# A change to a kernel

A Trainium2 kernel in raw Bass. Each change is traced through the code before it is run; then its result is given, and at the end why.

## The inputs

From the reference program:

~~~python
D_MODEL = 1024
BATCH = 1
SEQ = 512
DEPTH = 2
GLA_HEADS = 4
GLA_DK = 64
GLA_DV = 128
GLA_GATE_RANK = 16
GLA_GATE_TEMP = 16.0
GLA_CHUNK = 64
NSA_HEADS = 8
NSA_KV_GROUPS = 2
NSA_HPG = NSA_HEADS // NSA_KV_GROUPS
NSA_DH = 64
NSA_CMP_BLOCK = 32
NSA_CMP_STRIDE = 16
NSA_CMP_HIDDEN = 128
NSA_SEL_BLOCK = 64
NSA_TOPN = 16
NSA_WINDOW = 512
NSA_QBLOCK = 128
NSA_BRANCHES = 3
SGU_WIDTH = 2 * D_MODEL
SGU_GROUPS = 8
SGU_CHUNK = 128
FFN_HIDDEN = 4 * D_MODEL
NORM_EPS = 1e-6
NEG_BIG = -1e30
POS_BIG = 1e30
EVEN_PROJ_SIZES = (GLA_HEADS * GLA_DK, GLA_HEADS * GLA_DK, GLA_HEADS * GLA_DV, GLA_GATE_RANK, GLA_HEADS * GLA_DV, NSA_HEADS * NSA_DH, NSA_KV_GROUPS * NSA_DH, NSA_KV_GROUPS * NSA_DH, NSA_KV_GROUPS * NSA_DH, NSA_KV_GROUPS * NSA_DH, NSA_KV_GROUPS * NSA_DH, NSA_KV_GROUPS * NSA_DH, NSA_HEADS * NSA_BRANCHES)
EVEN_PROJ_WIDTH = sum(EVEN_PROJ_SIZES)
EVEN_MIX_WIDTH = GLA_HEADS * GLA_DV + NSA_HEADS * NSA_DH
DEPTH_2 = 1
HEAD_DIM = 64
N_HEADS_B = 4
def setup_inputs(seed=0):
    out = dict(first_inputs(seed))
    for name, value in second_inputs(seed + 1).items():
        if name != "x":
            out[name + "_2"] = value
    return out
def setup_inputs(seed=0):
    import zlib
    import numpy as np
    out = dict(_drawn_inputs(seed))
    spreads = {}
    factors = {'nsa_gate_b': 4.701,
     'o_ln_g': 3.8,
     'o_ln_b': 8.0,
     'b_ada_2': 6.216,
     'norm_mix_2': 8.0,
     'norm_ffn_2': 8.0,
     'norm_final_2': 2.781}
    for name, (base, spread) in spreads.items():
        noise = np.random.default_rng([zlib.crc32(name.encode()), seed]).standard_normal(out[name].shape)
        drawn = base * np.exp(spread * noise) if base else spread * noise
        out[name] = jnp.asarray(drawn.astype(out[name].dtype))
    for name, factor in factors.items():
        out[name] = (out[name] * factor).astype(out[name].dtype)
    return out
~~~

## The kernel

This version passes the check below. Parts that the changes do not touch are left out, as marked.

~~~python
from contextlib import ExitStack
import numpy as np
import concourse.bass as bass
from concourse import mybir
F32 = mybir.dt.float32
F32R = mybir.dt.float32r
I32 = mybir.dt.int32
ALU = mybir.AluOpType
ACT = mybir.ActivationFunctionType
AX = mybir.AxisListType
P = 128
SEQ, D = 512, 1024
NT = SEQ // P
# ... lines 14 to 18 left out
GQ, GK, GV, GLR, GR, NQ, KC = 0, 256, 512, 1024, 1040, 1552, 2064
KS, VS, KW, VW, NG = 2320, 2448, 2576, 2704, 2832
GLA_HEADS, CH = 4, 64
RANK = 16
NG_COLS = 24
CMP_N, CMP_STRIDE, CMP_BLOCK = 31, 16, 32
# ... lines 25 to 34 left out
    def link(self, instruction):
        instruction.then_inc(self.semaphore, 1)
        self.n = self.n + 1
        self.engine.wait_ge(self.semaphore, self.n)
    def enter(self, it, links):
        self.base, self.links = self.n, links
        self.n = it * links + self.base
    def leave(self, turns):
        self.n = self.base + turns * self.links
class Stage:
# ... lines 45 to 51 stand in the diff
             ("f1_up0", 6, 2), ("f1_down0", 6, 0), ("f1_up1", 6, 2), ("f1_down1", 6, 0),
             ("f1_up2", 4, 2), ("f1_down2", 4, 0),
             ("s_qk", 8, 2), ("s_v", 4, 2), ("s_small", 1, 1), ("s_upa", 1, 8), ("s_upb", 1, 8),
             ("s_ga", 4, 2), ("s_gb", 4, 2), ("s_out", 4, 0),
             ("g_up0", 12, 2), ("g_down0", 6, 0), ("g_up1", 10, 2), ("g_down1", 5, 0)]
    stages, n, u, done = {}, 0, 0, 0
    for name, count, units in order:
        stages[name] = Stage(n, count, u, done, units or 1)
        n += count
        u += count * units
        done += count * units if units else count + 3
    return stages, n, u
def program(nc, A, out, stop=None):
    S, N_TILES, N_UNITS = plan()
    TWO_PIECES = (S["e_cols"].first + 7, S["e_v"].first + 2, S["e_small"].first)
# ... lines 67 to 80 left out
    with ctx:
# ... lines 82 to 98 left out
        small = sb("small", [P, 64])
# ... lines 100 to 104 left out
        branch_gate = sb("branch_gate", [P, NT, NG_COLS])
# ... lines 106 to 112 left out
        def place(name, shape, at_kb, dt=F32):
            stack = ExitStack()
            if at_kb:
                arena[0] += 1
                stack.enter_context(nc.sbuf_tensor(f"pad{arena[0]}", [P, int(at_kb * KB_)], F32))
            t = stack.enter_context(nc.sbuf_tensor(name, shape, dt))
            stack.close()
            return t
        W_, M_, R_, E_, X_, Y_ = 0, 4, 20, 24, 34, 66
        work = place("work", [P, 2, SEQ], W_)
        m = place("m", [P, NT, D], M_)
# ... lines 124 to 131 left out
        k_s = place("k_s", [P, 2, SEQ], Y_ + 24)
        k_w = place("k_w", [P, 2, SEQ], Y_ + 28)
        x_c = place("x_c", [P, 4, SEQ], Y_ + 32)
# ... lines 135 to 140 stand in the diff
        gla_mask = place("gla_mask", [P, P], Y_ + 59)
        keep = place("keep", [P, SEQ], Y_ + 60)
        cmp_hid = place("cmp_hid", [P, 4, 32], Y_ + 62)
# ... lines 144 to 150 stand in the diff
        state = place("state", [P, 2, 8, P], M_ + 8)
        state_flat = place("state_flat", [P, 2, SEQ], M_ + 8)
        gn_inv = place("gn_inv", [P, 2, SEQ], M_ + 12)
        w_gate = place("w_gate", [P, 256], R_)
        gate_rows = place("gate_rows", [P, NG_COLS], R_ + 1)
        cmp_pos = place("cmp_pos", [P, 2, 16], R_ + 1.25)
# ... lines 157 to 159 left out
        prob = place("prob", [P, 2, 1280], E_)
        prob_n = place("prob_n", [P, 2, 1152], E_)
# ... lines 162 to 166 left out
        w_s = place("w_s", [P, 8, P], E_)
# ... lines 168 to 175 left out
        bias_near = place("bias_near", [P, SLOTS, 256], W_)
# ... lines 177 to 186 left out
        ps = ctx.enter_context(nc.psum_tensor("ps", [P, 8, 512], F32))
        ps_flat = ps[:, :, :].rearrange("p b c -> p (b c)")
        def sem(name):
            return ctx.enter_context(nc.semaphore(name))
        w_loaded = [sem("w_loaded_even"), sem("w_loaded_odd")]
        w_hi_ready, w_lo_ready = sem("w_hi_ready"), sem("w_lo_ready")
# ... lines 193 to 223 stand in the diff
        w_e, w_eo = rows(A["e_w_in"][0]), rows(A["e_w_out"][0])
        w_f1, w_f2 = [rows(A["ffn_w1"][l]) for l in range(2)], [rows(A["ffn_w2"][l]) for l in range(2)]
        w_o, w_oo = rows(A["o_w_in"][0]), rows(A["o_w_out"][0])
# ... lines 227 to 233 left out
        PASSES = ["e_out", "f0_down0", "f0_down1", "f0_down2", "o_out", "f1_down0", "f1_down1",
                  "f1_down2", "s_out", "g_down0", "g_down1"]
        order = ["E", "F0", "O", "F1", "S", "G"]
        last = order.index(stop) if stop else 5
        def runs(phase):
            return order.index(phase) <= last
# ... lines 240 to 280 left out
        def _(sp):
            def load(n, slot, pieces):
                if not isinstance(n, int) or n >= 2:
                    sp.wait_ge(w_lo_ready, n - 1)
                for dst, src in pieces:
                    sp.dma_start(dst, src).then_inc(w_loaded[slot], 16)
# ... lines 287 to 292 left out
            def load_listed(name, w, cols):
                for i, c in enumerate(cols):
                    s = (S[name].first + i) % 2
                    load(S[name].first + i, s, [(by8(w_raw, s), w[:, :, c:c + 256])])
            def load_rows(name, w, first_chunk):
# ... lines 298 to 301 left out
                tiles(sp, st, body)
            def load_pairs(name, w, first_block):
                st = S[name]
                with sp.Fori(0, st.count // 2) as it:
# ... lines 306 to 308 left out
            def row(src):
                sp.dma_start(row_gain[:, :], src.partition_broadcast(P)).then_inc(rows_loaded, 16)
            sp.dma_start(h[:, :, :], A["x"][0].rearrange("(t p) d -> p t d", p=P)).then_inc(x_loaded, 16)
            load_listed("e_cols", w_e, [GQ, GK, GR, GR + 256, NQ, NQ + 256, KC])
            two = [(S["e_cols"].first + 7, KS, KW), (S["e_v"].first + 2, VS, VW)]
            def load_two(n, a, b):
                s = n % 2
                load(n, s, [(by8(w_raw, s)[:, :, 0:P], w_e[:, :, a:a + P]),
                            (by8(w_raw, s)[:, :, P:2 * P], w_e[:, :, b:b + P])])
# ... lines 318 to 331 stand in the diff
            if runs("F0"):
                load_cols("f0_up0", w_f1[0], 0)
            def mlp_loads(l, rows_before, h_before, src):
                load_rows(f"f{l}_down0", w_f2[l], 0)
                sp.wait_ge(h_ready, h_before)
                row(src)
# ... lines 338 to 343 left out
            if runs("O"):
                load_cols("o_u", w_o, 0)
                sp.wait_ge(h_ready, 8)
                sp.dma_start(b_s_row[:, :, :].rearrange("p g t -> p (g t)"),
# ... lines 348 to 350 left out
                sp.wait_ge(y_ready, 16)
# ... lines 352 to 375 left out
            for t in range(NT):
                sp.wait_ge(final_done, t + 1)
                sp.dma_start(out[0].rearrange("(t p) d -> p t d", p=P)[:, t, :],
                             (m if runs("G") else h)[:, t, :]).then_inc(stored, 16)
            sp.wait_ge(stored, 16 * NT)
        @block.gpsimd
        def _(pool):
# ... lines 383 to 395 left out
            nc.gpsimd.memset(ones[:, :], 1.0).then_inc(consts_made, 1)
            n_squares = [0]
            def rstds(count):
                for _ in range(count):
# ... lines 400 to 403 left out
                    chain.link(nc.gpsimd.tensor_scalar(ss[:, c:c + 1], ss[:, c:c + 1], EPS, None, ALU.add))
# ... lines 405 to 407 left out
            chain.link(nc.gpsimd.affine_select(out=gla_mask[:, :], in_=gla_mask[:, :], compare_op=ALU.is_ge, fill=0.0,
                                               base=0, pattern=[[1, P]], channel_multiplier=-1))
            chain.link(nc.gpsimd.affine_select(out=gla_mask[:, CH:P], in_=gla_mask[:, CH:P], compare_op=ALU.is_ge,
# ... lines 411 to 423 stand in the diff
                if cc:
                    pool.wait_ge(ada_mm, cc)
                for k in range(DK):
# ... lines 427 to 432 left out
            def ada_use(k):
# ... lines 434 to 440 left out
                add = nc.gpsimd.tensor_tensor(ada_acc[:, :], ada_acc[:, :], ada_w[:, s, :], ALU.add)
                chain.link(add)
                if k == DK - 1:
                    pool.sem_inc(ada_sum, 1)
            if runs("F0"):
                pool.wait_ge(c_ready, 1)
# ... lines 447 to 449 left out
            if runs("O"):
# ... lines 451 to 454 left out
                last_.then_inc(s_masks, 1)
                for t in range(NT):
                    pool.wait_ge(ln_stat, t + 1)
                    chain.link(nc.gpsimd.tensor_scalar(mv[:, t, 1:2], mv[:, t, 1:2], EPS, None, ALU.add))
                    nc.gpsimd.tensor_tensor(mv[:, t, 1:2], mv[:, t, 1:2], neg_half[:, 0:1],
                                            ALU.pow).then_inc(ln_rstd, 1)
# ... lines 461 to 464 left out
            if runs("S"):
                pool.wait_ge(mm_done, S["s_v"].done)
                nc.gpsimd.iota(dist_i[:, :], pattern=[[-1, SEQ]], base=SEQ - P, channel_multiplier=1)\
                    .then_inc(f_made, 1)
                pool.wait_ge(f_made, 2)
# ... lines 470 to 473 left out
                nc.gpsimd.affine_select(out=far_neg[:, 0, :], in_=far_neg[:, 0, :], compare_op=ALU.is_ge, fill=NEG,
                                        base=DILATED[0][0] - (SEQ - P), pattern=[[1, SEQ]],
                                        channel_multiplier=-1).then_inc(f_made, 1)
# ... lines 477 to 480 left out
        def _(act):
            chain = Chain(act, act_chain)
            def split_hi(n, slot, arrived, used):
                act.wait_ge(w_loaded[slot], arrived)
                if not isinstance(used, int) or used > 0:
                    act.wait_ge(mm_done, used)
                nc.scalar.activation(w_hi[:, slot, :], w_raw[:, slot, :], ACT.Copy).then_inc(w_hi_ready, 1)
            def split_next(st, i, q, it):
                n = st.first + q + 1
                if isinstance(i, int) and st.first + i + 1 >= N_TILES:
                    return
                if isinstance(i, int) and isinstance(it, int):
                    n = st.first + i + 1
                    split_hi(n, n % 2, loaded(n), i * st.per + st.done)
                else:
                    split_hi(i + (st.first + 1), n % 2, it * (loaded(n + 2) - loaded(n)) + loaded(n),
                             i * st.per + st.done)
            def unit_wait(st, i, f, per=2):
                act.wait_ge(mm_done, i * per + (st.done + f + 1))
# ... lines 500 to 509 left out
            def splits(name):
                tiles(act, S[name], lambda i, q, it: split_next(S[name], i, q, it))
# ... lines 512 to 517 left out
            def transposed_hi(p):
                for k in range(DK):
                    if p < 4:
                        act.wait_ge(xt_done, DK * p + k + 1)
                        src, gain = ps[:, k, :], col_gain[:, p, k:k + 1]
                        nc.scalar.activation(x_hi[:, k, :], src, ACT.Copy, scale=gain).then_inc(x_hi_ready, 1)
                    else:
                        act.wait_ge(xt_value, DK * (p - 4) + k + 1)
                        nc.scalar.activation(x_hi[:, k, :], work[:, k % 2, :], ACT.Copy).then_inc(x_hi_ready, 1)
            def bank_pair(t):
                return ps_flat[:, t * 1024:(t + 1) * 1024]
            def post(pass_no, e, partial, h_before, p):
                for t in range(NT):
                    if partial:
                        act.wait_ge(m_added, m_adds[pass_no] + t + 1)
                    else:
                        act.wait_ge(mm_done, sum_done(pass_no, t))
                        chain.link(nc.scalar.activation(m[:, t, :], bank_pair(t), ACT.Copy))
                    square_m(t, e + t, m[:, t, :], bank_pair(t)).then_inc(squares, 1)
                for t in range(NT):
                    act.wait_ge(h_ready, h_before + t + 1)
                    square_m(t, e + NT + t, h[:, t, :], m[:, t, :]).then_inc(squares, 1)
            def copy_sum(pass_no):
                for t in range(NT):
                    act.wait_ge(mm_done, sum_done(pass_no, t))
                    nc.scalar.activation(m[:, t, :], bank_pair(t), ACT.Copy).then_inc(acc_free, 1)
            def cload(dst, src, s=consts_loaded):
                act.dma_start(dst, src, allow_slow_non_contiguous=True).then_inc(s, 16)
# ... lines 546 to 563 left out
            for x in range(2):
                for par in range(2):
                    src = A["nsa_cmp_pos"][0, x].rearrange("(a b) d -> b d a", b=2)
# ... lines 567 to 570 left out
            nc.scalar.activation(small[:, 0:1], h[:, 0, 0:1], ACT.Copy).then_inc(bank_free, 4)
            nc.scalar.activation(small[:, 1:2], h[:, 0, 0:1], ACT.Copy).then_inc(ex_done, 2)
            nc.scalar.activation(small[:, 2:3], h[:, 0, 0:1], ACT.Copy).then_inc(pt_done, 2)
# ... lines 574 to 578 left out
            for i in range(8):
                split_next(st, i, 0, i // 2)
                for f in range(2):
                    u, b_ = 2 * i + f, (st.unit + 2 * i + f) % 4
                    act.wait_ge(mm_done, st.done + u + 1)
                    src = ps[:, b_, :]
                    if u < 2 or 8 <= u < 12:
                        o = nc.scalar.activation(e_t[:, u, :], src, ACT.Copy, scale=HD ** -0.5)
                    elif u < 4:
                        o = nc.scalar.activation(e_t[:, u, :], src, ACT.Copy)
                    elif u < 8:
                        o = nc.scalar.activation(e_t[:, u, :], src, ACT.Silu)
                    elif u < 14:
                        x = u - 12
                        for g in range(2):
                            lo = ps[g * HD:(g + 1) * HD, b_, :]
                            nc.scalar.activation(x_c[0:HD, 2 * x + g, :], lo, ACT.Copy)
                            o = nc.scalar.activation(x_c[HD:P, 2 * x + g, 0:SEQ - 1], lo[:, 1:SEQ], ACT.Copy)
                    else:
                        k_dst = k_s if u == 14 else k_w
                        for g in range(2):
                            for half in range(2):
# ... lines 601 to 614 stand in the diff
            nc.scalar.activation(f_row[0:RANK, :], ps[0:RANK, st.unit % 4, :], ACT.Copy).then_inc(bank_free, 1)
            act.wait_ge(mm_done, st.done + 2)
# ... lines 617 to 638 stand in the diff
                chain.link(nc.scalar.activation(t1[:, b_, :], cum[:, b_, :], ACT.Abs))
# ... lines 640 to 645 stand in the diff
                nc.scalar.activation(t1[:, b_, :], cum[:, b_, :], ACT.Exp).then_inc(gla_exp, 1)
                act.wait_ge(gla_ops, 2 * b_ + 1)
# ... lines 648 to 653 stand in the diff
                nc.scalar.activation(k_end_t[:, v % 2, :], ps[:, 6 + v % 2, 0:P], ACT.Copy).then_inc(gla_ket, 1)
                act.wait_ge(gla_o, v + 1)
                nc.scalar.activation(o_gla[:, 2 * b_:2 * b_ + 2, t * P:(t + 1) * P],
                                     ps[:, 4:6, 0:P],
                                     ACT.Copy).then_inc(gla_oe, 1)
# ... lines 659 to 667 left out
            def exps_nsa(kind, U, su, half, t, it):
                s, nk = su % 2, P * (t + 1)
                st_ = att_stat[:, s, :]
                nc.scalar.activation(prob_n[:, s, 0:CMP_N], small_scores(s, CMP_N), ACT.Exp,
                                     bias=st_[:, 3:4])
                nc.scalar.activation(prob_n[:, s, P:P + nk], ps[:, 2 * s, 0:nk], ACT.Exp,
                                     bias=st_[:, 4:5], accum_out=st_[:, 7:8])
                return nc.scalar.activation(prob_n[:, s, P + nk:P + 2 * nk], ps[:, 2 * s + 1, 0:nk], ACT.Exp,
                                            bias=st_[:, 5:6], accum_out=st_[:, 8:9])
            def exps_dil(kind, U, su, half, t, it):
                s, nk, n0 = su % 2, P * (t + 1), P * min(2, t + 1)
                st_ = att_stat[:, s, :]
                nc.scalar.activation(prob[:, s, 0:n0], small_scores(s, n0), ACT.Exp,
                                     bias=st_[:, 4:5], accum_out=st_[:, 7:8])
                nc.scalar.activation(prob[:, s, n0:n0 + nk], ps[:, 2 * s, 0:nk], ACT.Exp,
                                     bias=st_[:, 4:5], accum_out=st_[:, 8:9])
                return nc.scalar.activation(prob[:, s, n0 + nk:n0 + 2 * nk], ps[:, 2 * s + 1, 0:nk], ACT.Exp,
                                            bias=st_[:, 4:5], accum_out=st_[:, 9:10])
            def exps_fox(kind, U, su, half, t, it):
                s, nk = su % 2, P * (t + 1)
                st_ = att_stat[:, s, :]
                return nc.scalar.activation(prob[:, s, 0:nk], ps[:, 2 * s, 0:nk], ACT.Exp,
                                            bias=st_[:, 4:5], accum_out=st_[:, 7:8])
            def attention(kind, exps):
                order_ = list(kind.turns())
                def body(it):
                    def exp_unit(su):
                        half, t, g0 = order_[su]
                        act.wait_ge(mx_done, it * kind.units + (kind.unit + su + 1))
# ... lines 697 to 699 left out
                    for su, (half, t, g0) in enumerate(order_):
                        n = kind.key_tiles(t)
                        for g in range(groups(n)):
                            width = P * min(4, n - 4 * g)
                            act.wait_ge(tr_done, it * kind.groups + (kind.group + g0 + g + 1))
                            nc.scalar.activation(prob_t[:, (g0 + g) % 2, 0:width], ps[:, 5 + (g0 + g) % 2, 0:width],
                                                 ACT.Copy).then_inc(pt_done, 1)
# ... lines 707 to 712 left out
            def mlp_up(l, part):
                st, base = S[f"f{l}_up{part}"], h2_base(f"f{l}_{part}")
                def turn(i, q, it):
                    split_next(st, i, q, it)
                    for f in range(2):
                        unit_wait(st, i, f)
                        act.wait_ge(h2_ready, i * 2 + (base + f + 1))
                        nc.scalar.activation(work[:, f, :], ps[:, bank(st, q, f), :], ACT.Relu).then_inc(bank_free, 1)
# ... lines 721 to 731 left out
            if runs("F0"):
                nc.scalar.activation(c_col[:, :], c_col[:, :], ACT.Silu).then_inc(c_ready, 1)
                mlp_layer(0, 1, 12)
            if runs("O"):
                act.dma_start(w_s[:, :, :], A["o_w_s"][0].rearrange("g t s -> t g s")).then_inc(sgu_loaded, 16)
                transposed_hi(2)
                for half in range(2):
                    act.wait_ge(ws_mm, half + 1)
                    nc.scalar.activation(w_st[:, 4 * half:4 * half + 4, :].rearrange("p g t -> p (g t)"),
                                         ps[:, 4 + half, :], ACT.Copy).then_inc(ws_copied, 1)
# ... lines 742 to 807 left out
            if runs("G"):
                transposed_hi(5)
                for part in range(2):
                    st, base, up_base = S[f"g_up{part}"], h2_base(f"g_{part}"), 12 * part
                    def turn(i, q, it, st=st, base=base, up_base=up_base):
                        split_next(st, i, q, it)
                        for f in range(2):
                            if q == 0:
                                unit_wait(st, i, f)
                                act.wait_ge(h2_ready, it * 2 + (base + f + 1))
                                nc.scalar.activation(work[:, f, :], ps[:, bank(st, q, f), :],
                                                     ACT.Silu).then_inc(bank_free, 1)
                            else:
                                act.wait_ge(up_ready, it * 2 + (up_base + f + 1))
                                act.sem_inc(bank_free, 1)
# ... lines 823 to 826 left out
                for t in range(NT):
                    act.wait_ge(h_ready, 20 + t + 1)
                    square_m(t, 40 + t, h[:, t, :], m[:, t, :]).then_inc(squares, 1)
        @block.vector
        def _(dve):
            chain = Chain(dve, dve_chain)
            def split_lo(n, slot):
                dve.wait_ge(w_hi_ready, n + 1)
                nc.vector.tensor_tensor(w_lo[:, slot, :], w_raw[:, slot, :], w_hi[:, slot, :].bitcast(F32),
                                        ALU.subtract).then_inc(w_lo_ready, 1)
            def split_next(st, i, q):
                if isinstance(i, int) and st.first + i + 1 >= N_TILES:
                    return
                split_lo(i + (st.first + 1), (st.first + q + 1) % 2)
            def splits(name):
                tiles(dve, S[name], lambda i, q, it: split_next(S[name], i, q))
            def taken(st, i, f, per=2):
                dve.wait_ge(bank_free, i * per + (4 + st.unit + f + 1))
# ... lines 845 to 852 left out
            def transposed_lo(p):
# ... lines 854 to 860 left out
                def value(k):
                    dve.wait_ge(xt_done, DK * p + k + 1)
                    nc.vector.tensor_scalar(work[:, k % 2, :], ps[:, k, :], col_gain[:, p, k:k + 1],
                                            col_bias[:, p - 4, k:k + 1], ALU.mult, ALU.add).then_inc(xt_value, 1)
# ... lines 865 to 873 left out
            def post(pass_no, e, partial, row_no):
                if partial:
                    add_sum(pass_no, False)
                dve.wait_ge(rows_loaded, 16 * row_no)
                for t in range(NT):
# ... lines 879 to 882 left out
                    nc.vector.tensor_tensor(h[:, t, :], h[:, t, :], m[:, t, :], ALU.add).then_inc(h_ready, 1)
                normed(e + NT)
            def add_sum(pass_no, free):
                for t in range(NT):
                    dve.wait_ge(mm_done, sum_done(pass_no, t))
                    add = nc.vector.tensor_tensor(m[:, t, :], m[:, t, :], bank_pair(t), ALU.add)
                    add.then_inc(m_added, 1)
# ... lines 890 to 892 left out
            nc.vector.memset(small[:, 16:17], 0.0).then_inc(h2_ready, 2)
            nc.vector.memset(small[:, 17:18], 0.0).then_inc(gate_used, 2)
            nc.vector.memset(small[:, 18:19], 0.0).then_inc(o_done, 2)
            normed(0)
# ... lines 897 to 903 stand in the diff
            nc.vector.tensor_tensor(branch_gate[:, :, :], branch_gate[:, :, :],
                                    gate_rows[:, :].unsqueeze(1).broadcast_to([P, NT, NG_COLS]),
                                    ALU.add).then_inc(gates_added, 1)
            dve.wait_ge(e_masks, 1)
            for b_ in range(2):
# ... lines 909 to 912 left out
                chain.link(nc.vector.tensor_tensor_scan(cum[:, b_, :], keep[:, :], cum[:, b_, :], 0.0,
                                                        ALU.mult, ALU.add))
                dve.sem_inc(gla_log, 1)
                c3 = cum[:, b_, :].rearrange("p (n c) -> p n c", c=CH)
# ... lines 917 to 928 stand in the diff
                    dve.wait_ge(gla_o, v - 1)
                for j in range(2):
                    o = nc.vector.copy_predicated(am[:, v % 2, j, :], gla_mask[:, :].bitcast(I32),
                                                  ps[:, j, 0:P])
                o.then_inc(gla_am, 1)
            chain.link(nc.vector.memset(state[:, :, 0, :], 0.0))
            keep_causal(0)
            for v in range(8):
                b_, t = divmod(v, 4)
                if v + 1 < 8:
                    keep_causal(v + 1)
                dve.wait_ge(gla_ds, v + 1)
                for c in range(2):
                    n = 2 * t + c
                    if n + 1 < 8:
                        chain.link(nc.vector.scalar_tensor_tensor(
                            state[:, b_, n + 1, :], state[:, b_, n, :], chunk_decay[:, b_, n:n + 1],
                            ps[:, 2 + c, 0:P], ALU.mult, ALU.add))
                dve.sem_inc(gla_s, 1)
            def inverse(hd):
# ... lines 949 to 951 left out
                chain.link(nc.vector.tensor_scalar(gn_inv[:, hd % 2, :], ps[:, 6 + hd % 2, :], 1.0 / P, EPS,
                                                   ALU.mult, ALU.add))
# ... lines 954 to 1029 left out
            def attention(kind, maxes, scale, hi, lo, first_block, links):
                order_ = list(kind.turns())
                def body(it):
# ... lines 1033 to 1038 left out
                    def take_out(su):
# ... lines 1040 to 1042 left out
                        src = out_bank(su % 2, half).unsqueeze(1)
# ... lines 1044 to 1228 left out
            if runs("G"):
# ... lines 1230 to 1249 left out
                dve.wait_ge(rows_loaded, 16 * 5)
                for t in range(NT):
                    dve.wait_ge(mm_done, sum_done(10, t))
                    chain.link(nc.vector.tensor_tensor(m[:, t, :], m[:, t, :], bank_pair(t), ALU.add))
                    chain.link(nc.vector.tensor_tensor(m[:, t, :], m[:, t, :], g2_row[:, :], ALU.mult))
                    nc.vector.tensor_tensor(h[:, t, :], h[:, t, :], m[:, t, :], ALU.add).then_inc(h_ready, 1)
# ... lines 1256 to 1260 left out
            else:
                for t in range(NT):
                    dve.wait_ge(h_ready, {"E": 4, "F0": 8, "O": 12, "F1": 16, "S": 20}[stop])
                    nc.vector.memset(small[:, 20 + t:21 + t], 0.0).then_inc(final_done, 1)
        @block.tensor
        def _(pe):
# ... lines 1267 to 1277 left out
            def turned(name, body=None):
                st = S[name]
                def turn(i, q, it):
# ... lines 1281 to 1283 left out
                    for f in range(2):
                        b_ = (st.unit + 2 * q + f) % 4
                        pe.wait_ge(bank_free, i * 2 + (st.unit + f + 1))
# ... lines 1287 to 1290 left out
                        o.then_inc(mm_done, 1)
                tiles(pe, st, turn)
            def straight(name):
                st = S[name]
                def turn(i, q, it):
                    s = (st.first + q) % 2
                    pe.wait_ge(w_lo_ready, i + (st.first + 1))
                    hi, lo = by8(w_hi, s), by8(w_lo, s)
                    for t in range(NT):
                        b_ = (st.unit + 2 * q + t // 2) % 4
                        if t % 2 == 0:
                            pe.wait_ge(bank_free, i * 2 + (st.unit + t // 2 + 1))
                        for k in range(DK):
                            toks = slice(t * P, (t + 1) * P)
                            o = mm3(ps[:, b_, (t % 2) * 256:(t % 2) * 256 + 256], x_hi[:, k, toks], x_lo[:, k, toks],
                                    hi[:, k, :], lo[:, k, :], k == 0, k == DK - 1)
                        if t % 2:
                            o.then_inc(mm_done, 1)
                tiles(pe, st, turn)
            def summed(name, pass_no, a_hi, a_lo, ready=None, base=0):
                st = S[name]
                def turn(i, s, first, last_):
# ... lines 1313 to 1316 left out
                    for t in range(NT):
# ... lines 1318 to 1324 left out
                        if last_ or t == NT - 1:
                            o.then_inc(mm_done, 1)
                for i in range(st.count):
                    turn(i, (st.first + i) % 2, i == 0, i == st.count - 1)
            def all_units(name):
                st = S[name]
                per = 2
                pe.wait_ge(bank_free, 4 + st.unit + st.count * per)
            pe.wait_ge(consts_made, 1)
# ... lines 1334 to 1340 stand in the diff
            pe.wait_ge(bank_free, st.unit + 1)
            hi, lo = by8(w_hi, s), by8(w_lo, s)
            for k in range(DK):
                o = mm3(ps[:, st.unit % 4, :], hi[:, k, 0:P], lo[:, k, 0:P], x_hi[:, k, :], x_lo[:, k, :],
                        k == 0, k == DK - 1)
            o.then_inc(mm_done, 1)
            pe.wait_ge(bank_free, st.unit + 2)
            for t in range(NT):
                toks = slice(t * P, (t + 1) * P)
                for k in range(DK):
# ... lines 1351 to 1374 stand in the diff
                    nc.tensor.matmul(ps[half * HD:(half + 1) * HD, 5, 32 * g:32 * g + CMP_N], cmp_w2[:, 0, :],
                                     cmp_hid[:, g, 0:CMP_N], start=True, stop=True)
            for g in range(2):
                o = nc.tensor.matmul(ps[0:CMP_N, 5, 64 + HD * g:64 + HD * (g + 1)], cmp_hid[:, 2 + g, 0:CMP_N],
# ... lines 1379 to 1385 stand in the diff
                if t == 0:
                    pe.wait_ge(gla_ops, 2 * b_ + 2)
                if v:
# ... lines 1389 to 1397 left out
            for v in range(8):
                b_, t = divmod(v, 4)
# ... lines 1400 to 1658 left out
~~~

## The check

Each version is built for the chip and then run in the instruction-level simulator with its race detector on. The run must end, and the outputs must be finite and agree with the reference within bounds. A version can fail by a data race, a semaphore race, a deadlock, NaN or inf, wrong values, a read of memory that it has not written, or a refusal by the build. The simulator fills memory that was never written with NaN and refuses most reads of bytes that still belong to an earlier tile.

## Change 1, to the kernel above

~~~diff
--- before.py
+++ after.py
@@ -45,7 +45,7 @@
     def __init__(self, first, count, unit, done, per):
         self.first, self.count, self.unit, self.done, self.per = first, count, unit, done, per
 def plan():
-    order = [("e_cols", 8, 2), ("e_v", 3, 2), ("e_small", 1, 2), ("e_out", 4, 0),
+    order = [("e_cols", 8, 2), ("e_small", 1, 2), ("e_v", 3, 2), ("e_out", 4, 0),
              ("f0_up0", 6, 2), ("f0_down0", 6, 0), ("f0_up1", 6, 2), ("f0_down1", 6, 0),
              ("f0_up2", 4, 2), ("f0_down2", 4, 0),
              ("o_u", 8, 2), ("o_v", 8, 2), ("o_out", 8, 0),
@@ -135,6 +135,7 @@
         o_gla = place("o_gla", [P, 4, SEQ], Y_ + 32)
         g_v = place("g_v", [P, NT, 512], Y_ + 40)
         v_sw = place("v_sw", [P, NT, 256], Y_ + 48)
+        cmp_x = place("cmp_x", [P, 2, 8, 2, CMP_N], W_)
         k_end = place("k_end", [P, 2, SEQ], Y_ + 52)
         am = place("am", [P, 2, 2, P], Y_ + 56)
         k_end_t = place("k_end_t", [P, 2, P], Y_ + 58)
@@ -144,7 +145,7 @@
         k_cmp = place("k_cmp", [P, 2, 32], Y_ + 62.5)
         v_cmp = place("v_cmp", [P, 2, HD], Y_ + 62.75)
         cmp_add = place("cmp_add", [P, NT, 32], Y_ + 63.25)
-        cmp_w1 = place("cmp_w1", [P, 2, 16, P], M_)
+        cmp_w1 = [place("cmp_w1_k", [P, 16, P], E_), place("cmp_w1_v", [P, 16, P], M_ + 8)]
         cmp_one = place("cmp_one", [P, NT, 32], Y_ + 59.5)
         cum = place("cum", [P, 2, SEQ], M_)
         t1 = place("t1", [P, 2, SEQ], M_ + 4)
@@ -193,31 +194,28 @@
         mm_done, bank_free = sem("mm_done"), sem("bank_free")
         acc_free, h2_ready = sem("acc_free"), sem("h2_ready")
         x_loaded, consts_loaded = sem("x_loaded"), sem("consts_loaded")
-        e_loaded, s_loaded, rows_loaded, c_loaded = sem("e_loaded"), sem("s_loaded"), sem("rows_loaded"), sem("c_loaded")
+        e_loaded, rows_loaded = sem("e_loaded"), sem("rows_loaded")
         sgu_loaded = sem("sgu_loaded")
         squares, rstd_ready, xs_ready = sem("squares"), sem("rstd_ready"), sem("xs_ready")
         xt_done, x_hi_ready, x_ready, xt_value = sem("xt_done"), sem("x_hi_ready"), sem("x_ready"), sem("xt_value")
         m_added = sem("m_added")
         act_chain, dve_chain, pool_chain = sem("act_chain"), sem("dve_chain"), sem("pool_chain")
-        consts_made, e_evac, e_masks, s_masks = sem("consts_made"), sem("e_evac"), sem("e_masks"), sem("s_masks")
+        consts_made, e_masks, s_masks = sem("consts_made"), sem("e_masks"), sem("s_masks")
         gates_raw, gates_added = sem("gates_raw"), sem("gates_added")
-        cmp_mm, cmp_act, cmp_vec = sem("cmp_mm"), sem("cmp_act"), sem("cmp_vec")
+        cmp_mm, cmp_act = sem("cmp_mm"), sem("cmp_act")
         gla_mm, gla_pre, gla_log, gla_exp, gla_ops = sem("gla_mm"), sem("gla_pre"), sem("gla_log"), sem("gla_exp"), sem("gla_ops")
         gla_a, gla_am, gla_ket, gla_ds, gla_s, gla_o, gla_oe = (sem(x) for x in (
             "gla_a", "gla_am", "gla_ket", "gla_ds", "gla_s", "gla_o", "gla_oe"))
         gn_sq, gn_mm, gn_ms, gn_rs, gn_done = (sem(x) for x in ("gn_sq", "gn_mm", "gn_ms", "gn_rs", "gn_done"))
         sc_done, mx_done, ex_done, pr_done, tr_done, pt_done, pv_done, o_done = (sem(x) for x in (
             "sc_done", "mx_done", "ex_done", "pr_done", "tr_done", "pt_done", "pv_done", "o_done"))
-        e_cmp_done = sem("e_cmp_done")
-        v_ready, ln_stat, ln_rstd, ln_done = sem("v_ready"), sem("ln_stat"), sem("ln_rstd"), sem("ln_done")
+        ln_stat, ln_rstd, ln_done = sem("ln_stat"), sem("ln_rstd"), sem("ln_done")
         ws_mm, ws_copied, mix_mm, mix_evac, y_ready = (sem(x) for x in ("ws_mm", "ws_copied", "mix_mm", "mix_evac", "y_ready"))
-        s_evac, f_made, f_sum, up_ready, gate_ready, mg_ready = (sem(x) for x in (
-            "s_evac", "f_made", "f_sum", "up_ready", "gate_ready", "mg_ready"))
+        f_made, f_sum, up_ready = sem("f_made"), sem("f_sum"), sem("up_ready")
         ada_loaded = [sem("ada_loaded0"), sem("ada_loaded1")]
-        ada_used, ada_sum, ada_mm, ada_mod, ada_cols, c_ready = (sem(x) for x in (
-            "ada_used", "ada_sum", "ada_mm", "ada_mod", "ada_cols", "c_ready"))
-        h_ready, gate_used, y_value, y_hi_ready, cmp_loaded = (sem(x) for x in (
-            "h_ready", "gate_used", "y_value", "y_hi_ready", "cmp_loaded"))
+        ada_sum, ada_mm, ada_mod, c_ready = sem("ada_sum"), sem("ada_mm"), sem("ada_mod"), sem("c_ready")
+        h_ready, gate_used, y_value, y_hi_ready, cmp_loaded, cmp_x_ready, cmp_step = (sem(x) for x in (
+            "h_ready", "gate_used", "y_value", "y_hi_ready", "cmp_loaded", "cmp_x_ready", "cmp_step"))
         final_done, stored = sem("final_done"), sem("stored")
         def rows(w):
             return w.rearrange("(k p) c -> p k c", p=P)
@@ -318,14 +316,14 @@
             load_two(*two[0])
             sp.wait_ge(xt_done, DK)
             for x in range(2):
-                sp.dma_start(cmp_w1[:, x, :, :],
+                sp.dma_start(cmp_w1[x][:, :, :],
                              A["nsa_cmp_w1"][0, x].rearrange("(a q) h -> q a h", q=P)).then_inc(cmp_loaded, 16)
-            load_listed("e_v", w_e, [GV, GV + 256])
-            load_two(*two[1])
             n = S["e_small"].first
             s = n % 2
             load(n, s, [(by8(w_raw, s)[:, :, 0:P], w_e[:, :, GLR:GLR + P]),
                         (by8(w_raw, s)[:, :, P:P + NG_COLS], w_e[:, :, NG:NG + NG_COLS])])
+            load_listed("e_v", w_e, [GV, GV + 256])
+            load_two(*two[1])
             load_rows("e_out", w_eo, 0)
             sp.wait_ge(o_done, 2 + 32)
             row(A["norm_g"][0, 1])
@@ -411,13 +409,14 @@
                                                fill=0.0, base=-CH, pattern=[[0, CH]], channel_multiplier=1))
             nc.gpsimd.memset(am[:, :, :, :], 0.0)
             nc.gpsimd.memset(v_cmp[:, :, :], 0.0)
-            nc.gpsimd.memset(prob_n[:, :, 0:P], 0.0)
             for t in range(NT):
                 for tile_, fill in ((cmp_add, NEG), (cmp_one, 0.0)):
                     nc.gpsimd.affine_select(out=tile_[:, t, :], in_=tile_[:, t, :], compare_op=ALU.is_ge, fill=fill,
                                             base=P * t - (CMP_BLOCK - 1), pattern=[[-CMP_STRIDE, 32]],
                                             channel_multiplier=1)
             nc.gpsimd.memset(keep[:, 0:SEQ:CH], 0.0).then_inc(e_masks, 1)
+            pool.wait_ge(cmp_mm, 1)
+            nc.gpsimd.memset(prob_n[:, :, 0:P], 0.0).then_inc(e_masks, 1)
             rstds(8)
             ada_n = [0, 0]
             def ada_chunk(cc):
@@ -601,14 +600,6 @@
                                 o = nc.scalar.activation(k_dst[half * HD:(half + 1) * HD, g, :],
                                                          ps[g * HD:(g + 1) * HD, b_, :], ACT.Copy)
                     o.then_inc(bank_free, 1)
-            st = S["e_v"]
-            for i in range(3):
-                split_next(st, i, 0, i // 2)
-                for f in range(2):
-                    act.wait_ge(mm_done, st.done + 2 * i + f + 1)
-                    src = ps[:, (st.unit + 2 * i + f) % 4, :].rearrange("p (t c) -> p t c", t=2)
-                    dst = g_v[:, 2 * f:2 * f + 2, 256 * i:256 * i + 256] if i < 2 else v_sw[:, 2 * f:2 * f + 2, :]
-                    nc.scalar.activation(dst, src, ACT.Copy).then_inc(bank_free, 1)
             st = S["e_small"]
             split_next(st, 0, 0, 0)
             act.wait_ge(mm_done, st.done + 1)
@@ -617,22 +608,6 @@
             nc.scalar.activation(branch_gate[:, :, :],
                                  ps[:, (st.unit + 1) % 4, 0:NT * NG_COLS].rearrange("p (t c) -> p t c", t=NT),
                                  ACT.Copy).then_inc(bank_free, 1)
-            act.wait_ge(gates_added, 1)
-            nc.scalar.activation(branch_gate[:, :, :], branch_gate[:, :, :], ACT.Sigmoid).then_inc(gates_raw, 1)
-            act.wait_ge(cmp_mm, 1)
-            chain.link(nc.scalar.activation(small[:, 8:10], ps[:, 4, 0:2], ACT.Copy))
-            for x in range(2):
-                for g in range(2):
-                    c = 2 * x + g
-                    o = nc.scalar.activation(cmp_hid[:, c, 0:CMP_N], ps[:, 4, 32 + 32 * c:32 + 32 * c + CMP_N],
-                                             ACT.Gelu_apprx_tanh, bias=small[:, 8 + x:9 + x])
-            o.then_inc(cmp_act, 1)
-            act.wait_ge(e_masks, 1)
-            act.wait_ge(cmp_mm, 2)
-            nc.scalar.activation(k_cmp[:, :, 0:CMP_N],
-                                 ps[:, 5, 0:64].rearrange("p (g c) -> p g c", g=2)[:, :, 0:CMP_N], ACT.Copy)
-            nc.scalar.activation(v_cmp[0:CMP_N, :, :], ps[0:CMP_N, 5, 64:192].rearrange("p (g c) -> p g c", g=2),
-                                 ACT.Copy).then_inc(cmp_act, 1)
             for b_ in range(2):
                 act.wait_ge(gla_mm, b_ + 1)
                 chain.link(nc.scalar.activation(cum[:, b_, :], ps[:, 6 + b_, :], ACT.Identity, bias=b_gate[:, b_:b_ + 1]))
@@ -640,6 +615,15 @@
                 chain.link(nc.scalar.activation(t1[:, b_, :], t1[:, b_, :], ACT.Exp, scale=-1.0))
                 chain.link(nc.scalar.activation(t1[:, b_, :], t1[:, b_, :], ACT.Ln, bias=1.0))
                 act.sem_inc(gla_pre, 1)
+            def take_v(i):
+                st = S["e_v"]
+                split_next(st, i, 0, i // 2)
+                for f in range(2):
+                    act.wait_ge(mm_done, st.done + 2 * i + f + 1)
+                    src = ps[:, (st.unit + 2 * i + f) % 4, :].rearrange("p (t c) -> p t c", t=2)
+                    dst = g_v[:, 2 * f:2 * f + 2, 256 * i:256 * i + 256] if i < 2 else v_sw[:, 2 * f:2 * f + 2, :]
+                    nc.scalar.activation(dst, src, ACT.Copy).then_inc(bank_free, 1)
+            take_v(0)
             for b_ in range(2):
                 act.wait_ge(gla_log, 2 * b_ + 1)
                 nc.scalar.activation(chunk_decay[:, b_, :], cum[:, b_, CH - 1:SEQ:CH], ACT.Exp)
@@ -648,6 +632,19 @@
                 nc.scalar.activation(t1[:, b_, :], cum[:, b_, :], ACT.Exp, scale=-1.0).then_inc(gla_exp, 1)
                 act.wait_ge(gla_log, 2 * b_ + 2)
                 nc.scalar.activation(k_end[:, b_, :], k_end[:, b_, :], ACT.Exp).then_inc(gla_exp, 1)
+            take_v(1)
+            take_v(2)
+            act.wait_ge(gates_added, 1)
+            nc.scalar.activation(branch_gate[:, :, :], branch_gate[:, :, :], ACT.Sigmoid).then_inc(gates_raw, 1)
+            act.wait_ge(cmp_mm, 1)
+            nc.scalar.activation(cmp_hid[:, :, 0:CMP_N], ps[:, 4, 0:4 * CMP_N].rearrange("p (c n) -> p c n", c=4),
+                                 ACT.Gelu_apprx_tanh).then_inc(cmp_act, 1)
+            act.wait_ge(e_masks, 2)
+            act.wait_ge(cmp_mm, 2)
+            nc.scalar.activation(k_cmp[:, :, 0:CMP_N],
+                                 ps[:, 5, 0:64].rearrange("p (g c) -> p g c", g=2)[:, :, 0:CMP_N], ACT.Copy)
+            nc.scalar.activation(v_cmp[0:CMP_N, :, :], ps[0:CMP_N, 5, 64:192].rearrange("p (g c) -> p g c", g=2),
+                                 ACT.Copy).then_inc(cmp_act, 1)
             for v in range(8):
                 b_, t = divmod(v, 4)
                 act.wait_ge(gla_a, v + 1)
@@ -897,7 +894,6 @@
             split_lo(0, 0)
             transposed_lo(0)
             splits("e_cols")
-            splits("e_v")
             splits("e_small")
             dve.wait_ge(e_loaded, 16 * 10)
             dve.wait_ge(bank_free, 4 + S["e_small"].unit + 2)
@@ -917,12 +913,27 @@
                 chain.link(nc.vector.tensor_tensor(k_end[:, b_, :].rearrange("p (n c) -> p n c", c=CH),
                                                    c3[:, :, CH - 1:CH].broadcast_to([P, 8, CH]), c3, ALU.subtract))
                 dve.sem_inc(gla_log, 1)
+            split_next(S["e_v"], 0, 0)
+            for b_ in range(2):
                 dve.wait_ge(gla_exp, 3 * b_ + 1)
                 nc.vector.tensor_tensor(e_t[:, b_, :], e_t[:, b_, :], t1[:, b_, :], ALU.mult).then_inc(gla_ops, 1)
                 dve.wait_ge(gla_exp, 3 * b_ + 3)
                 chain.link(nc.vector.tensor_tensor(k_end[:, b_, :], k_end[:, b_, :], e_t[:, 2 + b_, :], ALU.mult))
                 nc.vector.tensor_tensor(e_t[:, 2 + b_, :], e_t[:, 2 + b_, :], t1[:, b_, :], ALU.mult)\
                     .then_inc(gla_ops, 1)
+            split_lo(S["e_v"].first + 2, (S["e_v"].first + 2) % 2)
+            split_lo(S["e_v"].first + 3, (S["e_v"].first + 3) % 2)
+            dve.wait_ge(bank_free, 4 + 14)
+            for step in range(4):
+                x, part = divmod(step, 2)
+                if step >= 2:
+                    dve.wait_ge(cmp_step, step - 1)
+                for g in range(2):
+                    src = x_c[:, 2 * x + g, :].rearrange("p (c s) -> p s c", s=CMP_STRIDE)
+                    o = nc.vector.tensor_tensor(
+                        cmp_x[:, step % 2, :, g, :], src[:, 0:CMP_STRIDE:2, part:part + CMP_N],
+                        cmp_pos[:, x, 8 * part:8 * part + 8].unsqueeze(2).broadcast_to([P, 8, CMP_N]), ALU.add)
+                o.then_inc(cmp_x_ready, 1)
             def keep_causal(v):
                 dve.wait_ge(gla_a, v + 1)
                 if v >= 2:
@@ -1334,7 +1345,6 @@
             transposes(0, 0)
             pe.wait_ge(x_ready, DK)
             turned("e_cols")
-            straight("e_v")
             st = S["e_small"]
             s = st.first % 2
             pe.wait_ge(w_lo_ready, st.first + 1)
@@ -1351,24 +1361,21 @@
                     o = mm3(ps[:, (st.unit + 1) % 4, t * NG_COLS:(t + 1) * NG_COLS], x_hi[:, k, toks],
                             x_lo[:, k, toks], hi[:, k, P:P + NG_COLS], lo[:, k, P:P + NG_COLS], k == 0, k == DK - 1)
             o.then_inc(mm_done, 1)
-            pe.wait_ge(cmp_loaded, 32)
             pe.wait_ge(e_loaded, 16 * 10)
-            for x in range(2):
-                for a in range(16):
-                    nc.tensor.matmul(ps[:, 4, x:x + 1], cmp_w1[:, x, a, :], cmp_pos[:, x, a:a + 1],
-                                     start=(a == 0), stop=(a == 15))
-            for x in range(2):
-                for g in range(2):
-                    c = 2 * x + g
-                    for a in range(16):
-                        o = nc.tensor.matmul(ps[:, 4, 32 + 32 * c:32 + 32 * c + CMP_N], cmp_w1[:, x, a, :],
-                                             x_c[:, c, 2 * a:2 * a + CMP_STRIDE * (CMP_N - 1) + 1:CMP_STRIDE],
-                                             start=(a == 0), stop=(a == 15))
-            o.then_inc(cmp_mm, 1)
             pe.wait_ge(bank_free, 4 + st.unit + 1)
             for b_ in range(2):
                 nc.tensor.matmul(ps[:, 6 + b_, :], w_gate[0:RANK, b_ * P:(b_ + 1) * P], f_row[0:RANK, :],
                                  start=True, stop=True).then_inc(gla_mm, 1)
+            straight("e_v")
+            pe.wait_ge(cmp_loaded, 32)
+            for step in range(4):
+                x, part = divmod(step, 2)
+                pe.wait_ge(cmp_x_ready, step + 1)
+                for a in range(8):
+                    o = nc.tensor.matmul(ps[:, 4, 2 * CMP_N * x:2 * CMP_N * (x + 1)], cmp_w1[x][:, 8 * part + a, :],
+                                         cmp_x[:, step % 2, a, :, :].rearrange("p g c -> p (g c)"),
+                                         start=(part == 0 and a == 0), stop=(part == 1 and a == 7))
+                o.then_inc(cmp_step if step < 3 else cmp_mm, 1)
             pe.wait_ge(cmp_act, 1)
             for g in range(2):
                 for half in range(2):
@@ -1379,7 +1386,7 @@
                                      cmp_w2[:, 1, :], start=True, stop=True)
             o.then_inc(cmp_mm, 1)
             pe.wait_ge(cmp_act, 2)
-            pe.wait_ge(bank_free, 4 + st.unit + 2)
+            pe.wait_ge(bank_free, 4 + S["e_v"].unit + 6)
             def scores_gla(v):
                 b_, t = divmod(v, 4)
                 toks = slice(t * P, (t + 1) * P)
~~~

### Trace

1. Inventory, in diff order.
- `plan()`: e_small moves ahead of e_v, so tiles and units are renumbered.
- New `cmp_x` at `W_`.
- `cmp_w1` splits into `cmp_w1_k` at `E_` and `cmp_w1_v` at `M_ + 8`.
- Semaphores: several names go, and `cmp_x_ready` and `cmp_step` arrive.
- SP: loads reordered.
- Pool: the `prob_n` memset moves behind `cmp_mm` 1, with a second `e_masks` increment.
- ACT: e_v evacuation becomes `take_v`, the compression work moves later, and the bias path through `small[:, 8:10]` goes.
- DVE: e_v splits are spread out, and four `cmp_x` steps are added.
- PE: `straight("e_v")` moves after the gate matmul. Compression becomes four steps of 8 matmuls in bank 4. The last `bank_free` wait is renamed.

2. Numbering. e_cols has tiles 0-7 and units 0-15. e_small is tile 8 with units 16, 17. e_v is tiles 9-11 with units 18-23, and e_out starts at 12. `TWO_PIECES` becomes (7, 11, 8), following the loads that issue two pieces. SP loads 7, 8, 9, 10, 11 in that order, each gated by `w_lo_ready >= n - 1`. Slots are n % 2: tile 8 in slot 0, 9 in slot 1. The body of `loaded` is left out; its inputs are consistent.

3. Does the interleaving of splits deadlock? ACT's e_small turn splits tile 9 after `mm_done` 16, and DVE `splits("e_small")` supplies its low half. PE finishes tile 8 (`mm_done` 18), issues the gate matmuls, then starts e_v at `w_lo_ready` 10. ACT computes `t1`, then `take_v(0)` splits tile 10 at `mm_done` 18 and evacuates units 18, 19. DVE finishes the scans, which need `gla_pre`, and runs `split_next(S["e_v"], 0, 0)`, which is `split_lo(10)`. Neither needs the other's later work. Next ACT gives `gla_exp` and DVE answers with `gla_ops`. Then `take_v(1)` splits 11 and `take_v(2)` splits 12, matched by DVE's two explicit `split_lo` calls. PE's last wait, 4 + 18 + 6 = 28, is four initial increments plus 24 evacuations. No cycle appears.

4. Banks. e_v units 18-23 use banks 2, 3, 0, 1, 2, 3, and `take_v` computes the same banks from unit + 2i + f. The gate matmuls use banks 6, 7 and compression uses 4, 5. PE waits `bank_free` for each reuse of banks 0-3, so this is covered.

5. `cmp_x` size: 2·8·2·31·4 = 3968 bytes, inside the 4 KiB of `work`. Are all its sources written? The slice `src[:, 0:16:2, part:part + 31]` reaches column 31·16 + 14 = 510. The upper half of `x_c` lacks only column 511, which is never read. DVE already waited on `bank_free` 22, beyond units 12 and 13.

6. Arithmetic. Step (x, part) uses weight row `8 * part + a` with token 16(c + part) + 2a, equal to 16c + 2(8·part + a), the old index. Position columns `8 * part` to `8 * part + 8` match the same rows. Adding position before the matmul equals the former bias. PSUM columns are 62x + 31g + c, and ACT reads them as four groups of 31 in the order 2x + g. The x = 1 start comes after the x = 0 group has finished, so clearing the bank's written bits loses no sum (the Trainium skill, PSUM page: bits are cleared, not data).

7. Is the two-slot `cmp_x` safe? Step 2 rewrites slot 0 after `cmp_step` 1, and step 3 rewrites slot 1 after `cmp_step` 2. Each increment is attached to the last matmul of its step. Matmuls complete in program order, as the Trainium skill's TensorE page states. Closed by `dve.wait_ge(cmp_step, step - 1)`.

8. `cmp_w1_k` at `E_` takes 8 KiB, E_ to E_ + 8, under `prob_n`. Does the Pool memset of `prob_n[:, :, 0:P]` damage it? `pool.wait_ge(cmp_mm, 1)` puts the memset after step 3, and ACT later waits `e_masks` 2. Pool is not needed for `cmp_mm` 1 beyond its first `e_masks` increment, so there is no cycle. The left-out tenants of `E_` cannot be judged.

9. `cmp_w1_v` at `M_ + 8`: [P, 16, P] fp32 is 8 KiB, M_ + 8 to M_ + 16. `cum` (M_ to M_ + 4) and `t1` (M_ + 4 to M_ + 8) stay clear. `state` is [P, 2, 8, P] at `M_ + 8`, exactly the same bytes. Who first writes `state`? DVE does: `chain.link(nc.vector.memset(state[:, :, 0, :], 0.0))`. This covers M_ + 8 to M_ + 8.5 and M_ + 12 to M_ + 12.5, which are weight rows 0 and 8 of `cmp_w1_v`.

10. Which wait stands between PE's reads of those rows and this memset? PE reads row 0 in step 2, after `cmp_x_ready` 3, and row 8 in step 3, after `cmp_x_ready` 4. DVE's order is: step 2 waits `cmp_step` 1; step 3 waits `cmp_step` 2, which says only that PE step 1 is done; then `cmp_x_ready` 4; then `def keep_causal`, which emits nothing; then the memset. The first `gla_a` wait sits inside `keep_causal(0)`, called after the memset. Nothing on DVE waits for `cmp_mm` or a third `cmp_step` before the write. `chain.link` only makes DVE wait on its own finished instruction.

11. Could another path order them? The needed order is PE step 2 and step 3 reads before the DVE write. The last DVE wait on PE progress is `cmp_step` 2, before both. Earlier `gla_exp` and `bank_free` waits concern older work. PE step 3 begins only after DVE's fourth increment, which immediately precedes the memset, so the overlap is also likely in time. Before the change, ACT wrote `cum` only after `cmp_act`, so the DVE scan chain to `state` trailed all weight reads. Moving compression behind the scans removed that ordering.

12. Remaining places. `o_gla` shares `x_c`, but ACT writes it after `gla_o`, which PE issues after all compression steps, and those need DVE's reads finished. The gelu waits `cmp_mm` 1 and `k_cmp` waits `cmp_mm` 2. Removed semaphore names have no printed use left; uses in left-out lines cannot be checked.

13. Weighing. Numbering, splits, banks and arithmetic hold. The unordered DVE write of `state[:, :, 0, :]` over weights that PE still reads is present on every schedule. It could also zero row 8 and spoil values, but the race detector should meet the conflict first. The forecast is a data race between the `state` memset and the `cmp_w1_v` matmuls.

Verdict before the run: it fails with a data race (chance of passing: 4 in 100).

### Result

The version failed with a data race.

~~~text
RaceCondition: Single-core race (core 0)
WRITE(state) without proper synchronization with prior op READ(cmp_w1_v) which is PE instruction #843, but this WRITE is only synchronized with PE instructions through #842.
Prior Instruction I-7302 :  PE Matmult wait:S[cmp_x_ready]>=3 out=[dt.float32@ps_set+2110:[[4096, 128], [1, 62]]] in=[dt.float32@cmp_x_set:[[992, 128], [1, 62]], dt.float32@cmp_w1_v_set:[[2048, 128], [1, 128]]] start_tensor_calc=True stop_tensor_calc=False tile_size=(128, 128) tile_position=(0, 0) 
Current Instruction I-3455 : DVE Memset out=[dt.float32@state_set:[[2048, 128], [1024, 2], [1, 128]]] mode=Const constant=0  update:S[dve_chain]++1
~~~

## Trying a fix

Steps 9 to 11 found this fault. The message's `WRITE(state)` is their DVE memset at `M_ + 8`; its `READ(cmp_w1_v)` is the matmul waiting for `cmp_x_ready` 3, PE instruction #843. DVE is ordered only through #842. The repair must supply a wait covering every weight read: `cmp_mm` 1.

~~~diff
--- before.py
+++ after.py
@@ -943,4 +943,5 @@
                                                   ps[:, j, 0:P])
                 o.then_inc(gla_am, 1)
+            dve.wait_ge(cmp_mm, 1)
             chain.link(nc.vector.memset(state[:, :, 0, :], 0.0))
             keep_causal(0)
~~~

`cmp_mm` 1 is raised by the last matmul of the fourth step, so both weight halves have been read before the memset. That step needs only `cmp_x_ready` 4, which DVE gives before the new wait, so no cycle arises. The later `cmp_mm` increment follows on PE in order and cannot race the wait. The remaining risk is a hidden second fault among the left-out users of `E_` and `W_`; passing is likely. Chance of passing: 83 in 100.

The patched version passed the check.

The run confirms that `dve.wait_ge(cmp_mm, 1)` ends the race and that no second fault shows behind it in the simulator; the patched version was not run on a chip. It cures the fault: the memset zeroes rows 0 and 8, and the later of their two reads is the first matmul of the fourth step. A wait covering every weight read, as the try put it, is more than this memset strictly needs, but `cmp_mm` 1 is the first count that PE raises after that read. It gives up only the memset's overlap with the last two compression steps; `keep_causal(0)` waits for later PE work anyway.

## Why change 1 failed

The rule is in the overview page of the Trainium skill: engines run in parallel unless a semaphore orders them, and unsynchronised access to the same memory is a hazard. Before the change `cmp_w1` covered these bytes too, but ACT wrote `cum` only after `cmp_mm` 2, and DVE's scan and memset followed from that. A chip would be exposed as well: row 8 can be zeroed before step 3 reads it, giving wrong values (not run).

The trace in hindsight. Steps 9 to 11 decided it and hold: the shared bytes, rows 0 and 8, and `cmp_step` 2 as DVE's last wait on PE. Recounted: units 18-23, the final `bank_free` 28, 3968 bytes of `cmp_x`, token column 510. The patched version settles the doubts about interleaving (step 3), the `cmp_x` slots (step 7) and the `E_` placement with its delayed Pool memset (step 8) for the simulator only. Step 2 on `loaded`, step 8 on other tenants of `E_`, and step 12 on removed names rested partly on left-out lines. The spoiled values of step 13 are not run; step 13 named no separate second fault.

To carry over. When a stage that reads an overlaid buffer moves later on one engine, find the first write by each later tenant of those bytes and check that it is ordered, directly or through other engines, after the last read of the bytes it writes. An earlier handshake count such as `cmp_step` 2 does not give that order.
